# A change to a kernel

A Trainium2 kernel in Tile. Each change is traced through the code before it is run; then its result is given, and at the end why.

## The inputs

From the reference program:

~~~python
D_MODEL = 2048
BATCH = 1
SEQ = 256
DEPTH = 1
GRID_W = 64
WIN_H = 8
WIN_W = 16
Q_BLOCK = 128
HEAD_DIM = 128
NA_WIDTH = D_MODEL // 2
NA_HEADS = NA_WIDTH // HEAD_DIM
SSM_WIDTH = D_MODEL // 4
SSM_CH = 16
SSM_GROUPS = SSM_WIDTH // SSM_CH
SSM_STATE = 64
MEM_WIDTH = D_MODEL // 4
MEM_HEADS = 4
MEM_HEAD_DIM = MEM_WIDTH // MEM_HEADS
N_MEM = 256
MIX_WIDTH = NA_WIDTH + SSM_WIDTH + MEM_WIDTH
IN_WIDTH = 3 * NA_WIDTH + SSM_WIDTH + MEM_WIDTH
D_FF = 4 * D_MODEL
EPS = 1e-6
DT_MIN = 1e-3
DT_MAX = 1e-1
LAM_RE_MAX = -1e-4
kernel_name = "hybrid_natten_s5_memory_block"
_first_inputs = setup_inputs
_narrow_inputs = setup_inputs
~~~

The reference program's inputs, by name, type and shape:

~~~text
x: float32 [1, 256, 2048]
mem: float32 [1, 256, 2048]
norm_mix_pre: float32 [1, 2048]
w_in: float32 [1, 2048, 4096]
na_rpb: float32 [1, 8, 15, 31]
ssm_lam_re: float32 [1, 2, 32, 64]
ssm_lam_im: float32 [1, 2, 32, 64]
ssm_log_dt: float32 [1, 2, 32]
ssm_b_re: float32 [1, 2, 32, 64, 16]
ssm_b_im: float32 [1, 2, 32, 64, 16]
ssm_c_re: float32 [1, 2, 32, 16, 64]
ssm_c_im: float32 [1, 2, 32, 16, 64]
ssm_d: float32 [1, 32, 16]
w_glu: float32 [1, 512, 512]
b_glu: float32 [1, 512]
mem_norm: float32 [1, 2048]
w_mem_kv: float32 [1, 2048, 1024]
out_norm_na: float32 [1, 1024]
out_norm_ssm: float32 [1, 512]
out_norm_mem: float32 [1, 512]
w_out: float32 [1, 2048, 2048]
norm_mix_post: float32 [1, 2048]
norm_mlp_pre: float32 [1, 2048]
w_ff1: float32 [1, 2048, 8192]
w_ff2: float32 [1, 8192, 2048]
norm_mlp_post: float32 [1, 2048]
~~~

## The kernel

This version passes the check below. Parts that the changes do not touch are left out, as marked.

~~~python
import math
from contextlib import ExitStack
import numpy as np
import concourse.bass as bass
import concourse.tile as tile
from concourse import mybir
from concourse._compat import with_exitstack
from concourse.masks import make_identity
F32 = mybir.dt.float32
F32R = mybir.dt.float32r
I32 = mybir.dt.int32
AF = mybir.ActivationFunctionType
ALU = mybir.AluOpType
AX = mybir.AxisListType
PSUM = bass.MemoryType.PSUM
S = 256
D = 2048
KT = D // 128
DFF = 4 * D
GRID_W = 64
WIN_H = 8
WIN_W = 16
NAH = 8
# ... lines 24 to 29 stand in the diff
G1 = 6
HALF = DFF // 2 // 128
LASTK = 12
MARGIN = 200.0
MARGIN1 = 1200.0
NORM_ACT = 0
SH_V = 1e9
SH_G = 500.0
BACK_V, BACK_G, BACK_A = 2600.0, 4000.0, 2200.0
WARM0, WARM1 = 7, 10
GLU_AT = 1
V_PRE, V_MEM, V_NA, V_SSM, V_MO, V_POST, V_MLP, V_BGLU, V_D, NV = 0, 16, 32, 40, 44, 48, 64, 80, 84, 88
def plan():
    p = []
    def k_outer(m, cols, rows=KT):
        for k in range(rows):
            p.extend((m, k, c) for c in cols)
    def out_outer(m, cols, ks):
        for c in cols:
# ... lines 49 to 51 left out
    for cols in (range(4), range(4, 8)):
        for k in range(KT - 2, KT):
            p.extend(("w_mem_kv", k, c) for c in cols)
# ... lines 55 to 76 left out
def stream(mats):
    p = plan()
    out = np.empty((len(p) // CH, 128, CH, 128), np.float32)
    flat = {n: w.reshape(w.shape[0] // 128, 128, w.shape[1] // 128, 128) for n, w in mats.items()}
    for i, (m, k, c) in enumerate(p):
        out[i // CH, :, i % CH, :] = flat[m][k, :, c, :]
    return out.reshape(len(p) // CH, 128, CH * 128)
@with_exitstack
def hybrid_kernel(ctx: ExitStack, tc: tile.TileContext, A: dict, out: bass.AP, dbg=None):
    nc = tc.nc
    ctx.enter_context(tc.manual_schedule())
    mult, add, sub = ALU.mult, ALU.add, ALU.subtract
    clk = dict(V=0.0, G=0.0, A=0.0, E=0.0)
    chain = [None, 0.0]
    def book(e, cost):
        t = max(clk[e], clk["E"])
# ... lines 93 to 97 left out
    class Engine:
        def __init__(self, e, raw):
            self.e, self.raw = e, raw
        def __getattr__(self, name):
            f = getattr(self.raw, name)
            e = self.e
            def call(o, *a, **kw):
# ... lines 105 to 107 left out
                if e == "E":
# ... lines 109 to 117 left out
                elif e == "A":
# ... lines 119 to 127 left out
    V, G, ACT, PE = (Engine(e, r) for e, r in zip("VGAE", (nc.vector, nc.gpsimd, nc.scalar, nc.tensor)))
    const = ctx.enter_context(tc.tile_pool(name="const", bufs=1))
    wpool = ctx.enter_context(tc.tile_pool(name="wpool", bufs=3))
    small = ctx.enter_context(tc.tile_pool(name="small", bufs=4))
    ps = ctx.enter_context(tc.tile_pool(name="ps", bufs=1, space=PSUM))
    def acc():
        return ps.tile([128, 512], F32, name="acc", tag="bank", bufs=6)
    def att():
        return ps.tile([128, 512], F32, name="att", tag="bank", bufs=6)
    def big():
        return ps.tile([128, 1024], F32, name="big", tag="big", bufs=1)
    def tt(eng, o, a, b, op):
        eng.tensor_tensor(o, a, b, op=op)
    def stt(o, a, s, b, op0, op1):
        V.scalar_tensor_tensor(o, a, s, b, op0=op0, op1=op1)
    def ts(o, a, s1, op0, s2=None, op1=None, eng=None):
        if op1 is None:
            (eng or V).tensor_scalar(o, a, s1, None, op0=op0)
        else:
            (eng or V).tensor_scalar(o, a, s1, s2, op0=op0, op1=op1)
    def act(o, i, f=AF.Copy, **kw):
        ACT.activation(o, i, f, **kw)
# ... lines 150 to 156 stand in the diff
    nc.scalar.dma_start(vecs, A["vecs"])
    dummy = small.tile([128, 2], F32, name="dummy", bufs=1)
    act(dummy, BD[:, 0, 0:2], AF.Exp)
    lam = const.tile([128, 3, 32], F32, name="lam")
    nc.scalar.dma_start(lam, A["lam"])
    def keep_warm(p, n):
        for _ in range(n):
            PE.matmul(p[:, 0:128], BD[:, 0, :], BD[:, 1, :], start=True, stop=True, skip_group_check=True)
    keep_warm(acc(), WARM0)
    ident = const.tile([128, 128], F32, name="ident")
    make_identity(nc, ident)
    ones = const.tile([128, 2], F32, name="ones")
# ... lines 169 to 174 stand in the diff
    BACK = dict(V=BACK_V, G=BACK_G, A=BACK_A)
    def spawn(gen, pri=1, uses="VA", after=None):
        i = sum(1 for t in tasks if t[0] <= pri)
        tasks.insert(i, [pri, gen, clk[after] + MARGIN + MARGIN1 if after else clk["E"], uses])
        return gen
    def live(gen):
        return any(t[1] is gen for t in tasks)
    def step(t):
        chain[:] = ["", clk["E"]]
        try:
            more = next(t[1])
            t[2] = clk["E"] if more or not chain[0] else chain[1] + (MARGIN1 if t[0] <= 1 else 0.0)
# ... lines 187 to 191 left out
    def tick():
        for t in list(tasks):
            more = t[2] <= clk["E"]
            while more and all(clk[e] - clk["E"] < BACK[e] for e in t[3]):
                more = step(t)
    def drain(g):
        while live(g):
            me = next(t for t in tasks if t[1] is g)
            was = dict(clk)
            clk["E"] = max(clk["E"], me[2])
            step(me)
            if clk == was:
# ... lines 204 to 206 left out
                if clk == was:
                    clk["E"] += 500.0
    def after(ns):
        t = clk["E"] + ns
        while clk["E"] < t:
            yield
    def wait_for(g):
        while live(g):
            yield
    wsrc = A["w"]
# ... lines 217 to 222 left out
    class W:
        raw = {}
# ... lines 225 to 231 left out
    def w_dma(upto):
        while W.nd <= min(upto, NCHUNK - 1):
            c = W.nd
            for f in before_dma.pop(c, ()):
                f()
            W.raw[c] = wpool.tile([128, CH * 128], F32, name="wraw", tag="wraw", bufs=3)
            for a, b in zip(cuts(c), cuts(c)[1:]):
                nc.sync.dma_start(W.raw[c][:, a:b], wsrc[c][:, a:b])
            W.nd += 1
    def conv_high(c):
# ... lines 242 to 245 left out
        W.con[c] = tuple((hold[0] if keep else wpool).tile([128, CH * 128], F32R, name=n, tag=n, bufs=keep or 3)
                         for n in ("wh", "wl"))
        if c:
            act(W.con[c][0], W.raw[c])
    def conv_low(c):
        h, l = W.con[c]
        r = W.raw.pop(c)
        for a, b in zip(cuts(c), cuts(c)[1:]):
            if c == 0:
                act(h[:, a:b], r[:, a:b])
            tt(V, l[:, a:b], r[:, a:b], h[:, a:b].bitcast(F32), sub)
        W.end[c] = max(clk["A"], clk["V"])
        w_dma(c + PREF)
    def w_conv(upto):
        while W.nv <= min(upto, NCHUNK - 1):
            conv_high(W.nv)
            conv_low(W.nv)
            W.nv += 1
    def take(n):
        if W.pos == CH:
            if W.cur >= 0:
                del W.con[W.cur]
            W.cur += 1
            W.pos = 0
            w_conv(min(W.cur + AHEAD + max(0, min(4, W.cur + 11 - NCHUNK)), W.cap))
            if W.cur > 0:
                tick()
        elif W.pos == CH // 2:
            tick()
        h, l = W.con[W.cur]
        clk["E"] = max(clk["E"], W.end[W.cur])
        a, b = W.pos * 128, (W.pos + n) * 128
        W.pos += n
        return h[:, a:b], l[:, a:b]
    def mm3(o, wh, wl, xh, xl, start, stop):
        PE.matmul(o, wh, xh, start=start, stop=False, skip_group_check=True)
        PE.matmul(o, wh, xl, start=False, stop=False, skip_group_check=True)
        PE.matmul(o, wl, xh, start=False, stop=stop, skip_group_check=True)
    def mm_tok(o, fh, fl, wh, wl, start, stop):
        PE.matmul(o, fh, wh, start=start, stop=False, skip_group_check=True)
        PE.matmul(o, fh, wl, start=False, stop=False, skip_group_check=True)
        PE.matmul(o, fl, wh, start=False, stop=stop, skip_group_check=True)
    def rms(srcs, inv, name, bank=att, bcast=True, root=None, copy=True):
        v = small.tile([128, 2], F32, name="rv", tag="rv")
        if isinstance(srcs, list):
            p = bank()
            for i, s in enumerate(srcs):
                for t in range(2):
                    PE.matmul(p[:, t:t + 1], s[:, t * 128:(t + 1) * 128], ones[:, 0:1], start=(i == 0 and t == 0),
                              stop=(i == len(srcs) - 1), skip_group_check=True)
            ts(v, p[:, 0:2], inv, mult, EPS, add)
        else:
            V.tensor_reduce(v, srcs, axis=AX.X, op=add)
            ts(v, v, inv, mult, EPS, add)
        r = const.tile([128, 2], F32, name="rs_" + name)
# ... lines 301 to 307 left out
        for t in range(2):
            PE.matmul(p[:, 256 + t * 128:256 + (t + 1) * 128], r[:, t:t + 1].to_broadcast([128, 128]), ident,
                      start=True, stop=True, skip_group_check=True)
        if not copy:
            return r, p[:, 256:512]
        b = const.tile([128, 256], F32, name="rb_" + name, tag="rb", bufs=3)
# ... lines 314 to 316 left out
    def run(g):
        while True:
# ... lines 319 to 322 left out
    def rsqrt(r, v):
# ... lines 324 to 326 left out
        ts(h, v.bitcast(I32), 1, ALU.logical_shift_right)
        ts(y.bitcast(I32), h, -1.0, mult, 1597463007.0, add)
        ts(v, v, 0.5, mult)
        for i in range(3):
            tt(V, t, y, y, mult)
            stt(t, t, 1.0 if i < 2 else -1.0, v, mult, mult)
            stt(r if i == 2 else y, t, -1.5 if i < 2 else 1.5, y, add, mult)
    def rsqrt_pool(r, v):
# ... lines 335 to 337 left out
        tt(G, y, v, mhalf[:, 0:n], ALU.pow)
        tt(V, t, y, y, mult)
        stt(t, t, -0.5, v, mult, mult)
        stt(r, t, 1.5, y, add, mult)
# ... lines 342 to 344 left out
    a2 = A2.enter_context(tc.tile_pool(name="a2", bufs=1, side="right"))
# ... lines 346 to 349 left out
    def x_in(k0, k1):
        q = k0 // 8
        if q not in xst:
            xst[q] = a2.tile([128, 8, 256], F32, name="xst", tag="AB", bufs=2)
        nc.sync.dma_start(xst[q][:, k0 - 8 * q:k1 - 8 * q, :], A["xT"][:, k0:k1, :])
    def m_in(q):
        mst[q] = a1.tile([128, 4, 256], F32, name="mst", tag="xst", bufs=2)
        nc.sync.dma_start(mst[q], A["memT"][:, 4 * q:4 * q + 4, :])
    def sumsq(name, src, eng=None, **kw):
        if name not in sums:
            sums[name] = a1.tile([128, 256], F32, name="sum_" + name, tag="sums", bufs=2)
            act(sums[name], src, AF.Square, **kw)
            return
        q = a1.tile([128, 256], F32, name="sq", tag="sq", bufs=2)
        act(q, src, AF.Square, **kw)
        tt(G, sums[name], sums[name], q, add)
    def x_prep(k):
        src = xst[k // 8][:, k % 8, :]
        split(xH[:, k, :], xL[:, k, :], src, col(V_PRE, k))
    tokst, part = {}, {}
    TOK = D // 2
    def tok_in(name, i):
        tokst[name, i] = a1.tile([128, TOK], F32, name="tokst", tag="v", bufs=2)
        t, h = i // 2, i % 2
        nc.sync.dma_start(tokst[name, i], A[name][:, t, h * TOK:(h + 1) * TOK])
# ... lines 375 to 381 left out
    def m_prep(k):
        src = mst[k // 4][:, k % 4, :]
        m = a1.tile([128, 2, 256], F32R, name="memS", tag="asb", bufs=4)
        memS[k] = m
        split(m[:, 0, :], m[:, 1, :], src, col(V_MEM, k))
    def at(table, c, f, *a):
        table.setdefault(c, []).append(lambda: f(*a))
# ... lines 389 to 393 left out
            at(before_dma, c, x_in, k, k + 2)
        at(before_conv, c, x_prep, k)
        at(before_conv, 16 + k, m_prep, k)
    for q in range(4):
        at(before_dma, 10 + 2 * q if q < 2 else 14 + 4 * q, m_in, q)
        at(before_dma, 6 + 2 * q, tok_in, "xt", q)
        at(before_conv, 8 + 2 * q, tok_sum, "xt", q)
        at(before_dma, 16 + 2 * q, tok_in, "mt", q)
        at(before_conv, 18 + 2 * q, tok_sum, "mt", q)
# ... lines 403 to 410 stand in the diff
        lam_ops.append(lambda: ts(o, a, s1, op0, s2, op1, eng=G))
    def gt(o, a, b, op):
        lam_ops.append(lambda: tt(G, o, a, b, op))
    def horner(p, x, cs):
        gs(p, x, cs[0], mult, cs[1], add)
        for c in cs[2:]:
            gt(p, p, x, mult)
            gs(p, p, c, add, 1.0, mult)
    def nearest(k, x, f):
        gs(k, x, f, mult, 12582912.0, add)
        gs(k, k, -12582912.0, add, 1.0, mult)
    def minus(r, x, k, parts, t):
        for i, c in enumerate(parts):
            gs(t, k, -c, mult, 0.0, add)
            gt(r, x if i == 0 else r, t, add)
    def exp32(o, x):
        t, n, r = s32("t"), s32("k"), s32("r")
        ni = small.tile([128, 32], I32, name="eni", tag="eni", bufs=1)
        gs(o, x, 88.0, ALU.min, -87.0, ALU.max)
        nearest(n, o, 1.4426950408889634)
        minus(r, o, n, (0.693359375, -2.12194440054690583e-4), t)
        gs(ni, n, 127.0, add, 8388608.0, mult)
        horner(t, r, [1.0 / math.factorial(i) for i in range(7, 0, -1)] + [1.0])
        gt(o, t, ni.bitcast(F32), mult)
    lam_ops = []
    def lam_list():
        LR, LI, LD = lam[:, 0, :], lam[:, 1, :], lam[:, 2, :]
        dt, mag = s32("dt"), s32("mag")
        exp32(dt, LD)
        gs(lr, LR, LAM_RE_MAX, ALU.min, 3.0e38, ALU.min)
        gt(mag, lr, dt, mult)
        exp32(mag, mag)
        gt(th, LI, dt, mult)
        k, r, y, sn, cs, t = s32("k"), s32("r"), s32("y"), s32("sn"), s32("cs"), s32("t")
        q, c, s = s32("q"), s32("c"), s32("s")
        nearest(k, th, 2 / math.pi)
        minus(r, th, k, (1.5703125, 4.837512969970703125e-4, math.pi / 2 - 1.5703125 - 4.837512969970703125e-4), t)
# ... lines 448 to 451 left out
        gt(sn, t, r, add)
        horner(cs, y, [(-1.0) ** i / math.factorial(2 * i) for i in range(6, 0, -1)] + [1.0])
        nearest(q, k, 0.25)
        gs(t, q, -4.0, mult, 0.0, add)
        gt(k, k, t, add)
        gt(q, k, k, mult)
        gs(y, q, 1.0, ALU.is_equal, 1.0, mult)
        gt(k, k, y, mult)
        gs(y, q, 0.0, ALU.is_equal, 1.0, mult)
        gs(q, q, 4.0, ALU.is_equal, 1.0, mult)
        gt(y, y, q, sub)
        gt(c, cs, y, mult)
        gt(t, sn, k, mult)
        gt(c, c, t, sub)
        gt(s, sn, y, mult)
        gt(t, cs, k, mult)
# ... lines 468 to 474 stand in the diff
        gt(den, den, t, add)
        lam_ops.append(lambda: V.reciprocal(den, den))
        gs(r, lbr, -1.0, add, 1.0, mult)
        gt(a, r, lr, mult)
        gt(b, lbi, LI, mult)
        gt(a, a, b, add)
        gt(cfr, a, den, mult)
        gt(a, lbi, lr, mult)
        gt(b, r, LI, mult)
# ... lines 484 to 655 stand in the diff
        act(t, t, AF.Tanh, scale=math.sqrt(2.0 / math.pi))
        yield
        stt(yg[:, ut, :], t, 1.0, y, add, mult)
        if dbg:
# ... lines 660 to 700 stand in the diff
        yHL["H"] = a2.tile([128, 4, 256], F32R, name="yH", tag="AB", bufs=2)
        yHL["L"] = a2.tile([128, 4, 256], F32R, name="yL", tag="AB", bufs=2)
        half = const.tile([128, 1], F32, name="half")
        V.memset(half, 0.5)
        for ut in range(4):
            split(yHL["H"][:, ut, :], yHL["L"][:, ut, :], yg[:, ut, :], half)
            yield True
    def att_task(qk, vt, bias, hl, name, gcol):
        q, k = qk[:, 0, :], qk[:, 1, :]
        p = att()
        for t in range(2):
            PE.matmul(p[:, t * 256:(t + 1) * 256], q[:, t * 128:(t + 1) * 128], k, start=True, stop=True,
                      skip_group_check=True)
        P = a1.tile([128, 2, 256], F32, name="P", tag="asb", bufs=4)
        Pf = P.rearrange("p a b -> p (a b)")
        if bias is None:
            ts(Pf, p, -SCALE, mult)
        else:
            stt(Pf, p, -SCALE, bias.rearrange("p a b -> p (a b)"), mult, sub)
        mn = small.tile([128, 2], F32, name="mn", tag="mn")
        sm = small.tile([128, 2], F32, name="sm", tag="sm")
        V.tensor_reduce(mn, P, axis=AX.X, op=ALU.min)
        for t in range(2):
            act(P[:, t, :], P[:, t, :], AF.Exp, bias=mn[:, t:t + 1], scale=-1.0, accum_out=sm[:, t:t + 1])
        yield
        V.reciprocal(sm, sm)
        for t in range(2):
            if NORM_ACT:
                act(P[:, t, :], P[:, t, :], AF.Copy, scale=sm[:, t:t + 1])
            else:
                ts(P[:, t, :], P[:, t, :], sm[:, t:t + 1], mult)
        yield
        p = att()
        for kt in range(2):
            for t in range(2):
                PE.transpose(p[:, kt * 256 + t * 128:kt * 256 + (t + 1) * 128], P[:, t, kt * 128:(kt + 1) * 128],
                             ident)
# ... lines 738 to 740 left out
        p = att()
        for kt in range(2):
            PE.matmul(p[:, 0:256], vt[:, kt, :], PT[:, kt, :], start=(kt == 0), stop=(kt == 1),
                      skip_group_check=True)
        if gcol is None:
            act(hl, p[:, 0:256])
        else:
            split(hl[0], hl[1], p[:, 0:256], gcol)
        sumsq(name, p[:, 0:256])
# ... lines 750 to 761 stand in the diff
        st_rx["t"], st_rx["b"] = yield from rms(part["xt"], 1.0 / D, "x")
    pu = big()
    pq = [att(), att()]
    def g0out(o):
        return pu[:, o * 256:(o + 1) * 256] if o < 4 else pq[(o - 4) // 2][:, (o % 2) * 256:(o % 2) * 256 + 256]
    for k in range(KT):
        if k == 13:
            rx = spawn(rx_task(), pri=1)
        for o in range(8):
            wh, wl = take(1)
            mm3(g0out(o), wh, wl, xH[:, k, :], xL[:, k, :], start=(k == 0 and o % 2 == 0), stop=(k == KT - 1))
    qkm = a1.tile([128, MEMH, 2, 256], F32, name="qkm")
    drain(rx)
    def g0_evac():
        b = st_rx["b"]
        tt(V, uT, pu.rearrange("p (a b) -> p a b", a=4), b[:, None, :].to_broadcast([128, 4, 256]), mult)
        for j in range(2):
            tt(V, qkm[:, 2 * j:2 * j + 2, 0, :], pq[j].rearrange("p (a b) -> p a b", a=2),
# ... lines 780 to 789 stand in the diff
            if q == 1:
                yield
        ssm_done.append(1)
        if dbg:
            dbg("uT", uT.rearrange("p a b -> p (a b)"))
        yield
    ge = spawn(g0_evac(), pri=1)
    def rm_task():
        st_rx["mt"], st_rx["mb"] = yield from rms(part["mt"], 1.0 / D, "m")
# ... lines 799 to 806 left out
    def mem_v(k):
        wh, wl = take(4)
        m = memS[k]
        for t in range(2):
            s = slice(t * 128, (t + 1) * 128)
            mm_tok(pv[t], m[:, 0, s], m[:, 1, s], wh, wl, start=(k == 0), stop=(k == KT - 1))
    for k in range(KT):
        if k == 12:
            rm = spawn(rm_task(), pri=1)
# ... lines 816 to 829 left out
    for j in range(2):
        tt(V, qkm[:, 2 * j:2 * j + 2, 1, :], pk[j].rearrange("p (a b) -> p a b", a=2),
           st_rx["mb"][:, None, :].to_broadcast([128, 2, 256]), mult)
    for t in range(2):
        act(vm[:, t, :], pv[t], AF.Copy, scale=st_rx["mt"][:, t:t + 1])
    def mem_task():
        for h in range(MEMH):
            yield from att_task(qkm[:, h], vm[:, :, h * 128:(h + 1) * 128], None, (mixm[:, 0, h, :], mixm[:, 1, h, :]),
                                "mo", col(V_MO, h))
        st_rx["mo"], _ = yield from rms([sums["mo"]], 1.0 / 512, "mo", bcast=False)
    mt = spawn(mem_task(), pri=1, after="V")
    naT = []
    biasT = {}
    def load_bias(h):
        biasT[h] = a1.tile([128, 2, 256], F32, name="bias", tag="xst", bufs=2)
        nc.sync.dma_start(biasT[h], A["bias"][h])
    for g in range(2):
        pv2 = [acc(), acc()]
        for k in range(KT):
            wh, wl = take(4)
            for t in range(2):
                s = slice(t * 128, (t + 1) * 128)
                mm_tok(pv2[t], xH[:, k, s], xL[:, k, s], wh, wl, start=(k == 0), stop=(k == KT - 1))
        vt = a1.tile([128, 2, 512], F32, name="v", tag="v", bufs=2)
        for t in range(2):
            act(vt[:, t, :], pv2[t], AF.Copy, scale=rsX[:, t:t + 1])
        for h in range(4 * g, 4 * g + 4):
# ... lines 857 to 864 left out
            tt(V, qk, pp.rearrange("p (a b) -> p a b", a=2), rbX[:, None, :].to_broadcast([128, 2, 256]), mult)
            hh = h % 4
            naT.append(spawn(att_task(qk, vt[:, :, hh * 128:(hh + 1) * 128], biasT[h], yna[:, h, :], "na", None),
                             pri=1, after="V"))
    drain(mt)
    acc1 = a1.tile([128, 2, D], F32, name="acc1", tag="x16", bufs=2)
    mixn = a1.tile([128, 2, NAH, 256], F32R, name="mixn", tag="x16", bufs=2)
    def na_fin():
        for h in range(NAH):
            yield from wait_for(naT[h])
            split(mixn[:, 0, h, :], mixn[:, 1, h, :], yna[:, h, :], col(V_NA, h))
            yield
    def na_rms():
        yield from wait_for(nf)
        st_rx["na"], _ = yield from rms([sums["na"]], 1.0 / 1024, "na", bcast=False)
    nf = spawn(na_fin(), pri=1)
    nr = spawn(na_rms(), pri=1)
    def out_group(mh, ml, n):
        po = [acc(), acc()]
        for k in range(n):
            wh, wl = take(4)
            for t in range(2):
                s = slice(t * 128, (t + 1) * 128)
                mm_tok(po[t], mh[:, k, s], ml[:, k, s], wh, wl, start=(k == 0), stop=(k == n - 1))
        return po
    def quarter(o):
        return slice(o * 512, (o + 1) * 512)
    for o in range(4):
        po = out_group(mixm[:, 0], mixm[:, 1], 4)
        for t in range(2):
            act(acc1[:, t, quarter(o)], po[t], AF.Copy, scale=st_rx["mo"][:, t:t + 1])
    drain(nf)
    mixs = {}
    def glu():
        yH, yL = yHL["H"], yHL["L"]
# ... lines 900 to 913 left out
                t = a2.tile([128, 256], F32, name="gt", tag="gt", bufs=1)
# ... lines 915 to 923 left out
        return spawn(fin(), pri=0)
    def post1(o, po):
        yield from wait_for(nr)
# ... lines 927 to 977 left out
    pt = []
# ... lines 979 to 981 left out
    W.cap = W.cur + 2
# ... lines 983 to 986 left out
    for t, c, _ in parts:
# ... lines 988 to 1001 left out
    V.tensor_reduce(v1, s1, axis=AX.X, op=add)
# ... lines 1003 to 1032 left out
    def ff1(p, wh, wl, k, start, stop):
        PE.matmul(p[:, 0:512], wh, hs[:, k].rearrange("p a b -> p (a b)"), start=start, stop=False,
                  skip_group_check=True)
# ... lines 1036 to 1047 left out
    W.cap = NCHUNK
# ... lines 1049 to 1072 left out
    C = ExitStack()
# ... lines 1074 to 1078 left out
    def load_g3(o):
        g3t[o] = cp.tile([128, 512], F32, name="g3", tag="g3", bufs=2)
        nc.sync.dma_start(g3t[o], A["g3"][:, o * 512:(o + 1) * 512].to_broadcast([128, 512]))
    fs = small.tile([128, 2, 4], F32, name="fs", bufs=1)
    def f_evac(p, o):
# ... lines 1084 to 1086 left out
        stt(f, r, 0.0, r, ALU.max, mult)
        yield
        act(fH[:, o, :], f)
        tt(V, fL[:, o, :], f, fH[:, o, :].bitcast(F32), sub)
    def g1_evac():
        for o in range(G1):
            yield from f_evac(pg[o], o)
            yield
    s3 = small.tile([128, 2, 4], F32, name="s3", bufs=1)
    def x1_task():
# ... lines 1097 to 1101 left out
        V.tensor_reduce(vb, s3, axis=AX.X, op=add)
        ts(vb, vb, 1.0 / D, mult, EPS, add)
# ... lines 1104 to 1106 left out
    def fin_pre():
        load_g3(3)
        tt(V, r22, rt, rt, mult)
        stt(r24, r22, 1.0 / D, r22, mult, mult)
        V.tensor_reduce(vb, fs[:, :, 0:3], axis=AX.X, op=add)
        tt(V, vb, vb, r24, mult)
        ts(vb, vb, EPS, add)
    def fin(t, p):
        s = slice(t, t + 1)
        f, q = (cp.tile([128, 512], F32, name=n, tag=n, bufs=2) for n in ("fr", "ff"))
        act(q, p, AF.Square, accum_out=fs[:, t, 3:4])
        stt(v[:, s], fs[:, t, 3:4], r24[:, s], vb[:, s], mult, add)
        tt(V, f, p, g3t[3], mult)
        tt(G, y[:, s], v[:, s], mhalf[:, s], ALU.pow)
        tt(V, tn[:, s], y[:, s], y[:, s], mult)
        stt(tn[:, s], tn[:, s], -0.5, v[:, s], mult, mult)
        tt(G, y[:, s], y[:, s], r22[:, s], mult)
        stt(r[:, s], tn[:, s], 1.5, y[:, s], add, mult)
        c = slice(512, 1024)
        act(facc[:, t, c], facc[:, t, c], AF.Copy, scale=r[:, s])
        tt(G, facc[:, t, c], facc[:, t, c], x1[:, t, c], add)
        for o in (0, 2, 3, 1):
            c = slice(o * 512, (o + 1) * 512)
            if o != 1:
                stt(facc[:, t, c], facc[:, t, c] if o < 3 else f, r[:, s], x1[:, t, c], mult, add)
            nc.sync.dma_start(out[t, :, c], facc[:, t, c])
    fe = []
    ge = spawn(g1_evac(), 2)
    for half in range(2):
        o0 = G1 if half == 0 else 0
        for o in range(o0, HALF):
            if half == 0 and o == o0 + 10:
# ... lines 1139 to 1145 left out
            fe.append(spawn(f_evac(pp, o), 1))
        drain(fe[-1])
        if half == 0:
            xt = spawn(x1_task(), 3, "VA")
        else:
            drain(xt)
            B.close()
            E = ExitStack()
            hold.append(E.enter_context(tc.tile_pool(name="hp", bufs=1, side="right")))
        for o in range(4):
            if o < 3:
                po = [acc(), acc()]
            else:
                if half == 0:
                    plast = [big()[:, 0:512], acc()]
# ... lines 1161 to 1165 left out
            for k in range(HALF):
                wh, wl = take(4)
                for t in range(2):
# ... lines 1169 to 1171 left out
                    s = slice(t * 128, (t + 1) * 128)
                    mm_tok(po[t], fH[:, k, s], fL[:, k, s], wh, wl, start=(s0 and k == 0), stop=(s1 and k == HALF - 1))
            c = slice(o * 512, (o + 1) * 512)
# ... lines 1175 to 1181 left out
            if o < 3:
                for t in range(2):
                    if half == 0:
                        act(facc[:, t, c], po[t])
                    else:
                        tt(V, facc[:, t, c], po[t], facc[:, t, c], add)
                        q = cp.tile([128, 512], F32, name="ff", tag="ff", bufs=2)
                        act(q, facc[:, t, c], AF.Square, accum_out=fs[:, t, o:o + 1])
                        tt(G, facc[:, t, c], facc[:, t, c], g3t[o][:, :], mult)
        if half == 0:
            fH = cp.tile([128, HALF, 256], F32R, name="fH", tag="fH")
            fL = cp.tile([128, HALF, 256], F32R, name="fL", tag="fL")
# ... lines 1194 to 1200 stand in the diff
    def fmajor(a):
        return np.ascontiguousarray(a.T.reshape(KT, 128, a.shape[0]).transpose(1, 0, 2))
    def cols(v):
        return v.reshape(-1, 128).T
    A = {}
    A["w"] = stream({n: f(n) for n in ("w_in", "w_mem_kv", "w_glu", "w_out", "w_ff1", "w_ff2")})
    A["xT"] = fmajor(I["x"][0][PERM])
    A["memT"] = fmajor(I["mem"][0])
    A["vecs"] = np.ascontiguousarray(np.concatenate(
        [cols(f(n)) for n in ("norm_mix_pre", "mem_norm", "out_norm_na", "out_norm_ssm", "out_norm_mem",
                              "norm_mix_post", "norm_mlp_pre", "b_glu")] + [cols(f("ssm_d").reshape(-1))], axis=1))
    A["xt"] = np.ascontiguousarray(I["x"][0][PERM].reshape(2, 128, D).transpose(1, 0, 2))
    A["mt"] = np.ascontiguousarray(I["mem"][0].reshape(2, 128, D).transpose(1, 0, 2))
    A["post"] = np.ascontiguousarray(f("norm_mix_post").reshape(1, D))
    A["g3"] = np.ascontiguousarray(f("norm_mlp_post").reshape(1, D))
    def per_state(v):
        return v.reshape(2, 4, 4, 2, 64).transpose(3, 4, 1, 0, 2).reshape(128, 32)
# ... lines 1218 to 1235 stand in the diff
    r, c = t // GRID_W, t % GRID_W
    r0, c0 = np.clip(r - kh // 2, 0, rows - kh), np.clip(c - kw // 2, 0, GRID_W - kw)
    inside = ((r[None] >= r0[:, None]) & (r[None] < r0[:, None] + kh)
              & (c[None] >= c0[:, None]) & (c[None] < c0[:, None] + kw))
    dr = np.clip(r[None] - r[:, None] + WIN_H - 1, 0, 2 * WIN_H - 2)
    dc = np.clip(c[None] - c[:, None] + WIN_W - 1, 0, 2 * WIN_W - 2)
    b = np.where(inside[None], f("na_rpb")[:, dr, dc], np.float32(MASKED))
    b = b[:, PERM][:, :, PERM].reshape(NAH, 2, 128, S).transpose(0, 2, 1, 3)
    A["bias"] = np.ascontiguousarray(b.astype(np.float32, copy=False))
    return A
def kernel(**inputs):
    import concourse.bacc as bacc
    from concourse.bass_utils import run_bass_kernel_spmd
    arrays = {f"in_{k}_dram": v for k, v in arrange(inputs).items()}
    nc = bacc.Bacc("TRN2", target_bir_lowering=False, num_devices=1)
    A = {k[3:-5]: nc.dram_tensor(k, v.shape, mybir.dt.from_np(v.dtype), kind="ExternalInput").ap()
         for k, v in arrays.items()}
    out = nc.dram_tensor("out_0_dram", (2, 128, D), F32, kind="ExternalOutput").ap()
    with tile.TileContext(nc) as tc:
# ... lines 1255 to 1258 stand in the diff
~~~

## The check

Each version is built for the chip and then run in the instruction-level simulator with its race detector on. The run must end, and the outputs must be finite and agree with the reference within bounds. A version can fail by a data race, a semaphore race, a deadlock, NaN or inf, wrong values, a read of memory that it has not written, or a refusal by the build. The simulator fills memory that was never written with NaN and refuses most reads of bytes that still belong to an earlier tile. Tile gives a tile its slot at its first write; tiles of one tag take their slots in the order in which the code first writes them, while other ready work may be reordered; a deadlock over slots is found when the kernel is built. The race detector takes semaphore waits and drains, with what follows from them, as order. Queue order serves between TensorE's matmuls and transposes, except in the row-tile case below; on another engine it does not order a compute instruction's write after an earlier compute instruction's read, whatever the distance. It also counts as data races, when nothing orders them, two engines on one PSUM bank and 32-partition quadrant, reads included; two matmuls from different row tiles of one tiling mode into one bank and quadrant; and two Pool instructions in which different Q7 cores both read or both write the same 16 partitions, the cores being counted from each operand's start partition. A wait on an engine's compute instruction covers its earlier compute instructions. Most reads of SBUF or PSUM bytes last written under another tensor's name are refused, padding included.

## Change 1, to the kernel above

~~~diff
--- before.py
+++ after.py
@@ -24,6 +24,8 @@
 MEMH = 4
 EPS = 1e-6
 LAM_RE_MAX = -1e-4
+NB = S // 4
+LEV = 6
 SCALE = 128 ** -0.5
 MASKED = -3.0e38
 CH = 8
@@ -150,7 +152,7 @@
     def split(h, l, src, g):
         act(h, src, AF.Copy, scale=g)
         stt(l, src, g, h.bitcast(F32), mult, sub)
-    BD2 = const.tile([128, 2, 2, 128], F32, name="BD2")
+    BD2 = const.tile([128, 2, 7, 128], F32, name="BD2")
     V.memset(BD2.rearrange("p a b c -> p (a b c)"), 0.0)
     BD = BD2[:, 0]
     vecs = const.tile([128, NV], F32, name="vecs")
@@ -169,6 +171,8 @@
     G.memset(ones, 1.0)
     mhalf = const.tile([128, 2], F32, name="mhalf")
     G.memset(mhalf, -0.5)
+    pmask = const.tile([128, 2], F32, name="pmask")
+    V.tensor_reduce(pmask, ident.rearrange("p (a j c) -> p j a c", a=4, j=2), axis=AX.XY, op=add)
     def col(base, i=0):
         return vecs[:, base + i:base + i + 1]
     tasks = []
@@ -403,8 +407,8 @@
     n32 = [0]
     def t32(name):
         return const.tile([128, 32], F32, name=name)
-    lr, th, r2, lbr, lbi, cfr, cfi = (t32(n) for n in ("lr", "th", "r2", "lbr", "lbi", "cfr", "cfi"))
-    pw = const.tile([128, 7, 2, 32], F32, name="pw")
+    lr, th, lbr, lbi, cfr, cfi = (t32(n) for n in ("lr", "th", "lbr", "lbi", "cfr", "cfi"))
+    pw = a2.tile([128, LEV, 3, 32], F32, name="pw")
     def s32(name):
         return small.tile([128, 32], F32, name=name, tag=name, bufs=1)
     def gs(o, a, s1, op0, s2, op1):
@@ -468,7 +472,6 @@
         gt(s, s, t, add)
         gt(lbr, mag, c, mult)
         gt(lbi, mag, s, mult)
-        gt(r2, mag, mag, mult)
         den, a, b = k, q, sn
         gt(den, lr, lr, mult)
         gt(t, LI, LI, mult)
@@ -484,172 +487,161 @@
         gt(a, a, b, sub)
         gt(cfi, a, den, mult)
         lam_ops.append(lambda: lam_done.append(1))
-        pc, psn = c, s
-        for l in range(7):
-            a, b = pw[:, l, 0, :], pw[:, l, 1, :]
+        pc, psn = lbr, lbi
+        for l in range(-1, LEV):
+            a, b = (cs, sn) if l < 0 else (pw[:, l, 2, :], pw[:, l, 1, :])
             gt(t, psn, psn, mult)
             gt(a, pc, pc, mult)
             gt(a, a, t, sub)
             gt(b, pc, psn, mult)
             gt(b, b, b, add)
-            if l == 0:
-                gt(k, a, a, mult)
-                gt(t, b, b, mult)
-                gt(k, k, t, add)
-                gs(k, k, -0.5, mult, 1.5, add)
-                gt(a, a, k, mult)
-                gt(b, b, k, mult)
+            if l >= 0:
+                gs(pw[:, l, 0, :], b, -1.0, mult, 0.0, add)
             pc, psn = a, b
+        lam_ops.append(lambda: pw_done.append(1))
     def lam_task():
         lam_list()
         for f in lam_ops:
             f()
             if clk["G"] > clk["E"] + 1600.0:
                 yield
-    def idx(ut, d):
-        return slice(ut * 8 + d * 4, ut * 8 + d * 4 + 4)
-    W1BUFS = 1
-    W1, W1T, CC, TAB, HH = {}, {}, {}, {}, {}
-    TABOK, units = set(), []
-    def bc4(x, d, ut):
-        return x[:, idx(ut, d)][:, :, None].to_broadcast([128, 4, 32])
+    W0, CC, XS = {}, {}, {}
+    def bcd(x, u0, n, k):
+        return x[:, 8 * u0:8 * (u0 + n)][:, None, :, None].to_broadcast([128, 2, 8 * n, k])
+    uT = a2.tile([128, 4, 256], F32, name="uT")
+    U4 = a2.tile([128, 16, NB], F32, name="U4")
+    wx = a2.tile([128, 8, 4, 2, 16], F32, name="wx")
+    V.memset(wx.rearrange("p n l j b -> p (n l j b)"), 0.0)
     def prep_b(ut):
-        w = W1[ut] = a2.tile([128, 2, 2, 4, 64], F32, name="W1", tag="W1", bufs=W1BUFS)
-        nc.sync.dma_start(w, A["b"][:, ut])
+        W0[ut] = a2.tile([128, 2, 2, 4, 2, 16], F32, name="W0", tag="W0", bufs=2)
+        raw = W0[ut].rearrange("p d c q j b -> p (d c q j b)")[:, 0:256]
+        nc.sync.dma_start(raw, A["b"][:, ut])
+        w = a2.tile([128, 2, 2, 4, 4, 16], F32, name="W", tag="W", bufs=1)
         yield from after(6000.0)
+        par = a2.tile([128, 4, 2, 2, 4], F32, name="par", tag="par", bufs=1)
+        for i, x in enumerate((cfr, cfi, lbr, lbi)):
+            act(par[:, i], x[:, 8 * ut:8 * ut + 8].rearrange("p (d q) -> p d q", d=2)[:, :, None, :]
+                .to_broadcast([128, 2, 2, 4]))
+        for l in range(4):
+            o = w[:, :, :, :, l, :]
+            src = (w[:, :, :, :, l - 1, :].rearrange("p d c q b -> p (d c q) b") if l
+                   else raw.rearrange("p (n b) -> p n b", b=16))
+            r_, i_ = (par[:, 2 * min(l, 1) + i].rearrange("p d c q -> p (d c q)")[:, :, None].to_broadcast([128, 16, 16])
+                      for i in range(2))
+            t = a2.tile([128, 2, 2, 4, 16], F32, name="pt", tag="pt", bufs=1)
+            tt(V, t.rearrange("p d c q b -> p (d c q) b"), src, i_, mult)
+            tt(V, o.rearrange("p d c q b -> p (d c q) b"), src, r_, mult)
+            tt(V, o[:, :, 0], o[:, :, 0], t[:, :, 1], sub)
+            tt(V, o[:, :, 1], o[:, :, 1], t[:, :, 0], add)
+            yield True
+        yield
+        act(W0[ut].rearrange("p d c q j b -> p (d c q) j b"),
+            w[:, :, :, :, 0, :].rearrange("p d c q b -> p (d c q) b")[:, :, None, :].to_broadcast([128, 16, 2, 16]))
+        wt = a2.tile([128, 2, 2, 4, 128], F32, name="W1T", tag="W1T", bufs=1)
         for d in range(2):
-            ob = w[:, d, :, :, 32:64] if d == 0 else w[:, d, :, :, 0:32]
-            ol = w[:, d, :, :, 0:32] if d == 0 else w[:, d, :, :, 32:64]
-            t = a2.tile([128, 2, 4, 32], F32, name="pt", tag="pt", bufs=1)
-            for (o, s, r_, i_) in ((ob, ob, cfr, cfi), (ol, ob, lbr, lbi)):
-                tt(V, t, s, bc4(i_, d, ut)[:, None].to_broadcast([128, 2, 4, 32]), mult)
-                tt(V, o, s, bc4(r_, d, ut)[:, None].to_broadcast([128, 2, 4, 32]), mult)
-                tt(V, o[:, 0], o[:, 0], t[:, 1], sub)
-                tt(V, o[:, 1], o[:, 1], t[:, 0], add)
-                yield True
-        yield
-        wt = W1T[ut] = a2.tile([128, 2, 2, 2, 128], F32, name="W1T", tag="W1T", bufs=2)
+            for j in range(2):
+                h = slice(64 * j, 64 * j + 64)
+                act(wx[h, :, ::-1 if d == 0 else 1, j, :], w[h, d].rearrange("p c q l b -> p (c q) l b"))
+            yield
+            for c in range(2):
+                p = att()
+                for q in range(4):
+                    PE.transpose(p[:, q * 128:(q + 1) * 128], wx[:, 4 * c + q].rearrange("p l j b -> p (l j b)"), ident)
+                act(wt[:, d, c].rearrange("p q m -> p (q m)"), p)
+            yield
+        yield from until(lambda: ssm_done)
+        if ut % 2 == 0:
+            XS[ut // 2] = a2.tile([128, 2, 16, NB], F32, name="XS", tag="AB", bufs=2)
         for d in range(2):
             p = att()
+            X = p.rearrange("p (c q m) -> p c q m", c=2, q=4)
             for c in range(2):
-                for h in range(2):
-                    PE.transpose(p[:, (2 * c + h) * 128:(2 * c + h + 1) * 128],
-                                 w[:, d, c, 2 * h:2 * h + 2, :].rearrange("p a b -> p (a b)"), ident)
-            act(wt[:, d].rearrange("p a b c -> p (a b c)"), p)
+                for q in range(4):
+                    PE.matmul(X[:, c, q, :], wt[:, d, c, q, :], U4[:, 4 * ut + q, :], start=True, stop=True,
+                              skip_group_check=True)
+            c0 = 8 * (ut % 2) + 4 * d
+            o = XS[ut // 2][:, :, c0:c0 + 4, :]
+            act(o[:, :, :, ::-1] if d else o, X)
             yield
+        xs_done.add(ut)
     def prep_c(ut):
-        cc = CC[ut] = a2.tile([128, 2, 2, 2, 4, 32], F32, name="CC", tag="CC", bufs=2)
-        nc.sync.dma_start(cc[:, :, 0], A["c"][:, ut])
+        cc = CC[ut] = a2.tile([128, 4, 2, 8, 32], F32, name="CC", tag="CC", bufs=2)
+        nc.sync.dma_start(cc[:, 0], A["c"][:, ut])
         yield from after(6000.0)
-        for d in range(2):
-            C, L = cc[:, d, 0], cc[:, d, 1]
-            ts(C[:, 1], C[:, 1], -1.0, mult, 0.0, add, eng=G)
-            t = a2.tile([128, 2, 4, 32], F32, name="pt2", tag="pt2", bufs=1)
-            tt(G, t, C, bc4(lbi, d, ut)[:, None].to_broadcast([128, 2, 4, 32]), mult)
-            tt(G, L, C, bc4(lbr, d, ut)[:, None].to_broadcast([128, 2, 4, 32]), mult)
+        act(cc[:, 0, 1], cc[:, 0, 1], AF.Copy, scale=-1.0)
+        for l in range(1, 4):
+            C, L = cc[:, l - 1], cc[:, l]
+            t = a2.tile([128, 2, 8, 32], F32, name="ps", tag="ps", bufs=1)
+            tt(G, t, C, bcd(lbi, ut, 1, 32), mult)
+            tt(G, L, C, bcd(lbr, ut, 1, 32), mult)
             tt(G, L[:, 0], L[:, 0], t[:, 1], add)
             tt(G, L[:, 1], L[:, 1], t[:, 0], sub)
-            yield d == 0
+            yield True
+        yield
     def k0(ut):
         p = att()
-        w, cc = W1[ut], CC[ut]
+        cc = CC[ut]
         for d in range(2):
             for q in range(4):
-                b = (32, 64) if d == 0 else (0, 32)
                 for c in range(2):
-                    PE.matmul(p[32 * q:32 * q + 32, d * 32:d * 32 + 32], w[:, d, c, q, b[0]:b[1]],
-                              cc[:, d, 0, c, q, :], start=(c == 0), stop=(c == 1), skip_group_check=True,
+                    PE.matmul(p[32 * q:32 * q + 32, 96 * d:96 * d + 96],
+                              W0[ut][:, d, c, q].rearrange("p j b -> p (j b)"),
+                              cc[:, 0:3, c, 4 * d + q, :], start=(c == 0), stop=(c == 1), skip_group_check=True,
                               tile_position=(0, 32 * q))
         BD = BD2[:, ut % 2]
         for q in range(4):
             r = slice(32 * q, 32 * q + 32)
-            act(BD[r, :, r], p[r, 0:64].rearrange("p (a b) -> p a b", a=2))
-        stt(BD, ident[:, None, :].to_broadcast([128, 2, 128]), col(V_D, ut), BD, mult, add)
-    def table(ut, d):
-        T = TAB[ut, d] = a2.tile([128, 2, 4, 128], F32, name="tab", tag="tab", bufs=2)
-        t = a2.tile([128, 2, 4, 64], F32, name="tabt", tag="tabt", bufs=1)
-        G.memset(T[:, 0, :, 0:1], 1.0)
-        G.memset(T[:, 1, :, 0:1], 0.0)
-        for l in range(7):
-            k = 1 << l
-            def p(c):
-                return pw[:, l, c, idx(ut, d)][:, None, :, None].to_broadcast([128, 2, 4, k])
-            E, O = T[:, :, :, 0:k], T[:, :, :, k:2 * k]
-            tt(G, t[:, :, :, 0:k], E, p(1), mult)
-            tt(G, O, E, p(0), mult)
-            tt(G, O[:, 0], O[:, 0], t[:, 1, :, 0:k], sub)
-            tt(G, O[:, 1], O[:, 1], t[:, 0, :, 0:k], add)
-            if l >= 3:
-                yield True
-        yield
-        TABOK.add((ut, d))
-    uT = a2.tile([128, 4, 256], F32, name="uT")
-    U2 = a2.tile([128, 8, 128], F32, name="U2")
-    def unit(ut, d):
-        X = big()
-        X5 = X.rearrange("p (h c s m) -> p h c s m", h=2, c=2, s=2)
-        for c in range(2):
-            for q in range(4):
-                h = 64 * (q % 2)
-                PE.matmul(X5[:, q % 2, c, q // 2, :], W1T[ut][h:h + 64, d, c, q // 2, :], U2[h:h + 64, 2 * ut + q // 2, :],
-                          start=True, stop=True, skip_group_check=True)
-        T = TAB[ut, d]
-        AB = a2.tile([128, 2, 2, 512], F32, name="AB", tag="AB", bufs=2)
-        a, b = AB[:, 0], AB[:, 1]
-        a4 = a.rearrange("p c (q m) -> p c q m", q=4)
-        b4 = b.rearrange("p c (q m) -> p c q m", q=4)
-        for c in range(2):
-            Xc = X5[:, :, c].rearrange("p h s m -> p s h m")
-            tt(V, a4[:, c].rearrange("p (s h) m -> p s h m", s=2), Xc,
-               T[:, 0].rearrange("p (s h) m -> p s h m", s=2), mult)
-            tt(V, b4[:, c].rearrange("p (s h) m -> p s h m", s=2), Xc,
-               T[:, 1].rearrange("p (s h) m -> p s h m", s=2), mult)
-        big_free.append(1)
-        yield
-        tt(V, a[:, 0], a[:, 0], b[:, 1], add if d == 0 else sub)
-        tt(V, a[:, 1], a[:, 1], b[:, 0], sub if d == 0 else add)
-        for q in range(4):
-            i = ut * 8 + d * 4 + q
-            for c in range(2):
-                z = a[:, c, q * 128:(q + 1) * 128]
-                if d:
-                    z = z[:, ::-1]
-                V.tensor_tensor_scan(z, r2[:, i:i + 1].to_broadcast([128, 128]), z, 0.0, op0=mult, op1=add)
-            if q in (0, 2):
-                yield True
-        yield
-        n = 2 * ut + d
-        yield from until(lambda: n < 2 or n - 2 in h_free)
-        Hd = HH[ut, d] = a2.tile([128, 2, 4, 128], F32, name="H", tag="H", bufs=2)
-        tt(V, Hd, a4, T[:, 0][:, None].to_broadcast([128, 2, 4, 128]), mult)
-        tt(G, b4, a4, T[:, 1][:, None].to_broadcast([128, 2, 4, 128]), mult)
-        units.append(1)
-        tt(G, Hd[:, 0], Hd[:, 0], b4[:, 1], sub if d == 0 else add)
-        tt(G, Hd[:, 1], Hd[:, 1], b4[:, 0], add if d == 0 else sub)
-        yield
-    yg = a2.tile([128, 4, 256], F32, name="yg")
+            for j in range(2):
+                act(BD[r, 0:6, 32 * q + 16 * j:32 * q + 16 * j + 16],
+                    p[r, 0:192].rearrange("p (a b) -> p a b", a=6)[:, :, 16 * j:16 * j + 16], AF.Copy,
+                    scale=pmask[r, j:j + 1])
+        yield
+        tt(V, BD[:, 6, :], BD[:, 0, :], BD[:, 3, :], add)
+        stt(BD[:, 0:7:3, :], ident[:, None, :].to_broadcast([128, 3, 128]), col(V_D, ut), BD[:, 0:7:3, :], mult, add)
+    def tree(g):
+        X = XS[g]
+        cols = slice(16 * g, 16 * g + 16)
+        for up, l in [(1, l) for l in range(LEV)] + [(0, l) for l in range(LEV - 2, -1, -1)]:
+            h = 1 << l
+            d0 = 2 * h - 1 if up else 3 * h - 1
+            n = len(range(d0, NB, 2 * h))
+            dst, src = X[:, :, :, d0::2 * h], X[:, :, :, d0 - h:NB - h:2 * h]
+            t = a2.tile([128, 2, 16, NB // 2], F32, name="ps", tag="ps", bufs=1)[:, :, :, 0:n]
+            tt(G, t, src[:, ::-1], pw[:, l, 0:2, cols][:, :, :, None].to_broadcast([128, 2, 16, n]), mult)
+            tt(G, dst, dst, t, add)
+            tt(G, t, src, pw[:, l, 2, cols][:, None, :, None].to_broadcast([128, 2, 16, n]), mult)
+            tt(G, dst, dst, t, add)
+            yield True
+        yield
+    yg = uT
     yHL = {}
     def ssm_out(ut):
         p = att()
         BD = BD2[:, ut % 2]
-        for i in range(2):
-            PE.matmul(p[:, i * 128:(i + 1) * 128], BD[:, i, :], uT[:, ut, i * 128:(i + 1) * 128], start=(i == 0),
+        for n, (m, i, k, o) in enumerate(((6, 1, 2, 1), (0, 0, 1, 0), (3, 3, 1, 3), (1, 0, 2, 1), (4, 2, 2, 1),
+                                          (2, 0, 1, 2), (5, 3, 1, 1))):
+            PE.matmul(p[:, o * NB:(o + k) * NB], BD[:, m, :], uT[:, ut, i * NB:(i + k) * NB], start=(n == 0),
                       stop=False, skip_group_check=True)
-        for i in range(2):
+        H = XS[ut // 2]
+        for i in range(4):
             for d in range(2):
-                lam_c = (d == 0) == (i == 0)
+                l = (i + 1) % 4 if d == 0 else (4 - i) % 4
                 for c in range(2):
                     for q in range(4):
-                        o0, h0, n = (0, 0, 128) if not lam_c else (1, 0, 127) if d == 0 else (0, 1, 127)
-                        PE.matmul(p[32 * q:32 * q + 32, i * 128 + o0:i * 128 + o0 + n],
-                                  CC[ut][:, d, 1 if lam_c else 0, c, q, :], HH[ut, d][:, c, q, h0:h0 + n],
-                                  start=False, stop=(d == 1 and c == 1), skip_group_check=True,
+                        h = H[:, c, 8 * (ut % 2) + 4 * d + q, :]
+                        if d == 0:
+                            o0, h = (1, h[:, 0:NB - 1]) if l else (0, h)
+                        else:
+                            o0, h = (0, h[:, NB - 2::-1]) if l else (0, h[:, ::-1])
+                        n = NB - 1 if l else NB
+                        PE.matmul(p[32 * q:32 * q + 32, i * NB + o0:i * NB + o0 + n], CC[ut][:, l, c, 4 * d + q, :],
+                                  h, start=False, stop=(i == 3 and d == 1 and c == 1), skip_group_check=True,
                                   tile_position=(0, 32 * q))
-        y = a2.tile([128, 256], F32, name="gy", tag="gy", bufs=1)
+        y = yg[:, ut, :]
         t = a2.tile([128, 256], F32, name="gt", tag="gt", bufs=1)
         act(y, p[:, 0:256])
         act(t, p[:, 0:256], AF.Square)
-        h_free.update((2 * ut, 2 * ut + 1))
+        out_done.add(ut)
         yield
         ts(t, t, 0.044715, mult, 1.0, add, eng=G)
         tt(G, t, t, y, mult)
@@ -660,41 +652,33 @@
             dbg(f"y{ut}", y)
         yield
     ssm_done = []
-    def tab_task():
-        for n in range(8):
-            while n - len(units) >= 2:
-                yield
-            yield from table(n // 2, n % 2)
-    prepb, prepc, k0s, unit_end, big_free, lam_done = set(), set(), set(), set(), [], []
+    prepb, prepc, k0s, trees, out_done, xs_done, lam_done, pw_done = set(), set(), set(), set(), set(), set(), [], []
     def until(f):
         while not f():
             yield
     def prep_task():
         yield from until(lambda: lam_done)
         for ut in range(4):
-            yield from until(lambda: ut < W1BUFS or ut - W1BUFS in k0s)
+            yield from until(lambda: ut < 2 or ut - 2 in k0s)
             yield from prep_b(ut)
-            prepb.add(ut)
-    def unit_task(par):
-        for n in range(par, 8, 2):
-            ut, d = n // 2, n % 2
-            yield from until(lambda: ssm_done and ut in prepb and (ut, d) in TABOK and len(big_free) == n
-                             and n - len(units) < 2)
-            yield from unit(ut, d)
-            unit_end.add(n)
-    h_free = set()
+    def pool_task():
+        for g in range(2):
+            for ut in (2 * g, 2 * g + 1):
+                yield from until(lambda: ut < 2 or ut - 2 in out_done)
+                yield from prep_c(ut)
+                prepc.add(ut)
+            yield from until(lambda: pw_done and 2 * g in xs_done and 2 * g + 1 in xs_done)
+            yield from tree(g)
+            trees.add(g)
     def k0_task():
-        yield from until(lambda: lam_done)
         for ut in range(4):
-            yield from until(lambda: ut < 2 or 2 * ut - 4 in h_free)
-            yield from prep_c(ut)
-            yield from until(lambda: ut in prepb)
-            k0(ut)
+            yield from until(lambda: ut in prepc and ut in W0 and (ut < 2 or ut - 2 in out_done))
+            yield from k0(ut)
             k0s.add(ut)
             yield
     def ssm_task():
         for ut in range(4):
-            yield from until(lambda: 2 * ut + 1 in unit_end and ut in k0s)
+            yield from until(lambda: ut // 2 in trees and ut in k0s)
             yield from ssm_out(ut)
         yield from ssm_fin()
     def ssm_fin():
@@ -750,12 +734,10 @@
         yield
     def first():
         yield from lam_task()
-        spawn(tab_task(), 7, "G")
-        spawn(unit_task(0), 4, "VG")
-        spawn(unit_task(1), 4, "VG")
+        spawn(pool_task(), 4, "G")
     spawn(first(), 2, "G")
     spawn(prep_task(), 3, "VA")
-    spawn(k0_task(), 3, "GA")
+    spawn(k0_task(), 3, "VA")
     st = spawn(ssm_task(), 5, "GA")
     st_rx = {}
     def rx_task():
@@ -780,10 +762,10 @@
                b[:, None, :].to_broadcast([128, 2, 256]), mult)
         yield
         for q in range(4):
-            for i in range(2):
-                o = U2[64 * (q % 2) + 32 * i:64 * (q % 2) + 32 * i + 32, q // 2:8:2, :]
-                s = uT[32 * q:32 * q + 32, :, i * 128:(i + 1) * 128]
-                if i:
+            for i in range(4):
+                o = U4[32 * i:32 * i + 32, q:16:4, :]
+                s = uT[32 * q:32 * q + 32, :, i * NB:(i + 1) * NB]
+                if i % 2:
                     act(o, s)
                 else:
                     V.tensor_copy(o, s)
@@ -1194,7 +1176,7 @@
     E.close()
     X1.close()
     C.close()
-PERM = np.concatenate([np.arange(0, S, 2), np.arange(1, S, 2)])
+PERM = np.concatenate([np.arange(i, S, 4) for i in range(4)])
 def arrange(inputs):
     I = {k: np.asarray(v) for k, v in inputs.items()}
     f = lambda n: I[n][0]
@@ -1218,18 +1200,14 @@
     ldt = np.broadcast_to(f("ssm_log_dt")[:, :, None], (2, 32, 64))
     A["lam"] = np.ascontiguousarray(np.stack([per_state(f("ssm_lam_re")), per_state(f("ssm_lam_im")), per_state(ldt)],
                                              axis=1))
-    def blocks(re, im):
-        z = np.zeros((2, 64, 4, 2, 2, 4, 2, 16), np.float32)
-        for c, a in enumerate((re, im)):
-            a = a.reshape(2, 4, 4, 2, 64, 16).transpose(3, 4, 1, 0, 2, 5)
-            for j in range(2):
-                z[j, :, :, :, c, :, j, :] = a[j]
-        return z.reshape(128, 4, 2, 2, 4, 32)
-    b = blocks(f("ssm_b_re"), f("ssm_b_im"))
-    A["b"] = np.zeros((128, 4, 2, 2, 4, 64), np.float32)
-    A["b"][:, :, 0, :, :, 32:] = b[:, :, 0]
-    A["b"][:, :, 1, :, :, :32] = b[:, :, 1]
-    A["c"] = blocks(f("ssm_c_re").transpose(0, 1, 3, 2), f("ssm_c_im").transpose(0, 1, 3, 2))
+    def blocks(re, im, axis):
+        return np.stack([a.reshape(2, 4, 4, 2, 64, 16).transpose(3, 4, 1, 0, 2, 5).reshape(128, 4, 2, 4, 16)
+                         for a in (re, im)], axis=axis)
+    A["b"] = np.ascontiguousarray(blocks(f("ssm_b_re"), f("ssm_b_im"), 3).reshape(128, 4, 256))
+    c = blocks(f("ssm_c_re").transpose(0, 1, 3, 2), f("ssm_c_im").transpose(0, 1, 3, 2), 2).reshape(128, 4, 2, 8, 16)
+    A["c"] = np.zeros((128, 4, 2, 8, 32), np.float32)
+    for j in range(2):
+        A["c"][64 * j:64 * j + 64, ..., 16 * j:16 * j + 16] = c[64 * j:64 * j + 64]
     rows = S // GRID_W
     kh, kw = min(WIN_H, rows), WIN_W
     t = np.arange(S)
@@ -1255,4 +1233,4 @@
         hybrid_kernel(tc, A, out)
     r = run_bass_kernel_spmd(nc, [arrays], core_ids=[0])
     y = np.asarray(r.results[0]["out_0_dram"])
-    return np.ascontiguousarray(y.transpose(1, 0, 2)).reshape(1, S, D)
+    return np.ascontiguousarray(y.reshape(4, NB, D).transpose(1, 0, 2)).reshape(1, S, D)
~~~

### Trace

1. Hunks in order.
- Constants `NB=64`, `LEV=6`.
- `BD2` grows to [128,2,7,128].
- `pmask` is new, reduced from `ident`.
- `r2` goes; `pw` moves to `a2` as [128,6,3,32].
- The power loop runs from l=-1 and sets `pw_done`.
- `prep_b`, `prep_c` and `k0` are rewritten; `tree` replaces tables, units and scan. Tags `W0`(2), `W`, `par`, `pt`, `W1T`(1), `AB`(2), `CC`(2), `ps`(1).
- `yg = uT`; `ssm_out` works in four phases.
- Tasks: `pool_task` is new, and the gates are `out_done`, `xs_done`, `trees`.
- U4 is filled from uT; PERM, the host layouts and the output unpermute change.

2. `pmask`: ident columns split as 4 x 2 x 16, reduced over a and c, give 1 where (p%32)//16 == j. Shape [128,2] matches. G writes `ident` and V reads it; Tile orders that.

3. Powers. l=-1 gives (cs,sn)=λ². l=0 gives λ⁴ in pw[0], and l=5 gives λ^128. `pw[:, l, 0, :]` is -im, slot 1 im, slot 2 re. The outputs never alias pc or psn. `cfr` and `cfi` are finished before `sn` and `cs` are overwritten. Correct.

4. `prep_b` layout. The host stacks c at axis 3, giving d,c,q,b: 2·2·4·16=256, which is `raw`. For l=0 the factors are par 0,1 (cfr,cfi); for l=1..3 they are par 2,3 (lbr,lbi). `o[:, :, 0]` and `t[:, :, 1]` are both [128,2,4,16]. With d=0, `wx` phase i holds λ^(3-i)B; with d=1, λ^iB. The other j columns stay zero from the memset. After the transpose, rows are (phase,j,b), matching `U4[32*i:32*i+32, q:16:4, :]`. Each PSUM tile is 512 floats, one bank.

5. Tree by hand. Up l=0: dst 1,3..63 and src 0,2..62, 32 each. l=5: dst 63, src 31. Down l=4: dst 47, src 31. l=0: dst 2..62, src 1..61, 31 each, inside the 32-wide `ps`. The reversed src against (-im, im) gives re -= im·src_im and im += im·src_re. `dst` and `src` are disjoint positions. All Pool operands start at partition 0, so each core keeps its own 16 partitions. The multiplier at h is (λ⁴)^h. A correct inclusive scan.

6. `ssm_out`. d=0: l=(i+1)%4; i=3 uses H directly, the rest use block m-1 at offset 1. d=1: l=(4-i)%4; i=0 direct, the rest use `h[:, NB-2::-1]`, stored 62..0, which is blocks 1..63. Local terms: m=6 serves phases 1,2 with lag zero both ways; m=0 phase 0; m=3 phase 3; 1,4 are lag one; 2,5 lag two. Every required pair is present once. D is added to slots 0,3,6 after slot 6 is summed, so once each. `start` stands only on the first matmul and clears the bank's bits; later matmuls overwrite clear columns and add on set ones, as the Trainium skill's PSUM page describes. All matmuls have K=128, so no differing row tiles.

7. `k0`: lhsT has B in both j halves, and rhs C is zero outside its j. Row copy j' times column j is kept only for j'=j by `scale=pmask[r, j:j+1]`. p[r,0:192] is 6 x 32. The second d's start in a quadrant clears bits of a finished group only, and data remain. Correct.

8. `prep_c`: slot c=1 holds -Cim. L0 = Cre·lbr + (-Cim)·lbi and L1 = (-Cim)·lbr - Cre·lbi. Right signs. Host index 4d+q agrees.

9. Does `yg = uT` destroy input? The matmuls of ut read uT[:,ut] before `act(y, ...)`; U4 was copied before `ssm_done`, which gates X. Other ut slices are untouched.

10. Slots. AB: xst0, xst1, XS0, XS1, yH, yL, at most 8192 bytes each. XS0 is written after `ssm_done`, and yH follows all of `ssm_out`. CC(2) is issued after out_done 0, BD2 likewise. W0(2) is issued after k0s 0. Cycle search: tree 0 needs xs 0,1; these need `ssm_done` only. k0(1) needs prepc 1, which precedes tree 0. prep_b(3) needs k0s 1. No cycle.

11. Is W0 complete when `k0` reads it? The gate is `ut in prepc and ut in W0`, but `W0[ut]` enters the dictionary at the start of `prep_b`, before `raw` is expanded; the second half is written only by the later act. For ut=0: prep_b starts at `lam_done`, waits 6000, then 16 V ops. prep_c(0) starts after the roughly 41 power operations, waits 6000, then does 12 Pool products and sums. It is later by a good margin.

12. For ut=1: prep_b(0) stays in `until(lambda: ssm_done)`, so W0[1] appears only after the g0 evacuation. Its act follows 6000 ns plus V work. If prepc already held 1 then, `k0(1)` would be emitted at once and read the unwritten half. The pool side: lam is some 110 small Pool operations, then the powers, then two prep_c, each 6000 ns plus 12 operations of 512 elements. At the GPSIMD page's 2.2 ns per element these are about 1.1 µs each, some 20 µs per prep_c. That places prepc 1 near 80 µs; g0 ends near 50 to 60 µs, and W0[1] is expanded near 70 µs. Safe on this estimate, but `book` is left out, so it is not proven.

13. For ut=2,3: prepc 2 comes after tree 0 and out_done 0, tens of microseconds after W0[2] is expanded. W0[3] follows k0s 1 and prep_b(2), also ahead of prepc 3.

14. Space. const: BD2 +5120, pw -1792, r2 -128, pmask small: about +3.2 KiB. a2: W +4096, par +256, CC +8192, ps +4096, wx +4096, pw +2304, less pt2 1024, tab 8192, tabt 2048, H 8192, yg 4096, gy 1024: -1536. Net growth under 2 KiB while a2 lives; the total cannot be formed from printed lines.

15. Output: PERM places token 4m+i at 64i+m; reshape(4,NB,D).transpose(1,0,2) inverts it. The bias uses the same PERM.

16. Weighing: arithmetic, layouts, slots and waits close. The riskiest new access is k0(1)'s read of W0[1], held only by Pool being slower than the expansion; were it early, unwritten bytes would be read. The forecast is a pass, with that read as the main doubt and space the second.

Verdict before the run: it passes the check (chance of passing: 64 in 100).

### Result

The version read memory that it had not written, or went out of bounds.

~~~text
RuntimeError: Attempt to read data for sbuf tensor W0_768 (id: 112) accessed memory that's uninitialized
~~~

## Trying a fix

Steps 11 and 12 found it: `W0_768` is a `W0` tile that `k0` reads because `ut in W0` holds from allocation. The repair must signal the expanding act; `prepb`, now otherwise unused, can do so without waiting for the rest of `prep_b`.

~~~diff
--- before.py
+++ after.py
@@ -538,4 +538,5 @@
         act(W0[ut].rearrange("p d c q j b -> p (d c q) j b"),
             w[:, :, :, :, 0, :].rearrange("p d c q b -> p (d c q) b")[:, :, None, :].to_broadcast([128, 16, 2, 16]))
+        prepb.add(ut)
         wt = a2.tile([128, 2, 2, 4, 128], F32, name="W1T", tag="W1T", bufs=1)
         for d in range(2):
@@ -673,5 +674,5 @@
     def k0_task():
         for ut in range(4):
-            yield from until(lambda: ut in prepc and ut in W0 and (ut < 2 or ut - 2 in out_done))
+            yield from until(lambda: ut in prepc and ut in prepb and (ut < 2 or ut - 2 in out_done))
             yield from k0(ut)
             k0s.add(ut)
~~~

`k0(ut)` can now be emitted only after the act that writes all 512 elements of `W0[ut]`, so Tile sees the write before the read. No wait cycle arises: the act needs neither `ssm_done` nor `k0s` of the same `ut`, and the slot wait on `k0s` reaches back two. No tile is added, so space is unchanged. What remains is a wrong value or race that the early stop hid; the hand-checked layouts and scan make that the smaller risk. Chance of passing: 84 in 100.

The patched version passed the check.

The run confirms the cure: `k0` now waits until the expanding act has been issued; the patched version was not run on a chip. The patch adds no excess order and gives up only the early, unsound `k0`. The forecast's "the act needs neither `ssm_done`" holds for ut=0 only: `prep_task` runs in sequence, and `prep_b(0)` waits for `ssm_done`. That wait closes no cycle.

## Why change 1 failed

Dependencies follow code order, so a read emitted before a write does not wait for it; the rule comes from the code's structure, while the message shows only the read. The old `k0_task` was protected by its wait for `ut in prepb`, added after `prep_b` ended. A chip would be harmed: wrong or stale weights enter the matmuls (not run).

The trace in hindsight. Steps 11 and 12 found the place and the mechanism; step 12 then closed it with "Safe on this estimate". The times behind it (80 µs, 50 to 60 µs, 70 µs) were not derived from printed lines. The roughly 20 µs per `prep_c` was, but from a wrong count: of its 12 Pool operations only the six products cover 512 elements, while the six on `L[:, 0]` and `L[:, 1]` cover 256. At the same rate that gives about 16 µs, so by step 12's own method `prepc` holds 1 earlier than it put it. Step 13 closed ut=2 and 3 by similar guesses, and step 11 closed ut=0 by "a good margin".

No wait in the printed code ties `prepc` for one `ut` to the expansion of that `ut`, and the diff shows `yield from until(lambda: ut in prepb)` removed with nothing equal in its place. That left the order of emission to the booked clocks, which the printed lines do not settle, and `prep_c(1)` lacks the `ssm_done` wait that delays `prep_b(1)`. Step 16 ranked this first among the doubts, yet said that the waits close and forecast a pass on a timing guess. Step 10's "these need `ssm_done` only" left out `lam_done`, for which `prep_task` waits first; that closes no cycle. The patched version replaces the guess with a wait.

To carry over. When a change replaces a "finished" flag with membership in the dictionary that holds the tile, check where the key is inserted against the last write that the reader needs. The read must be emitted after that write, by the gate or by another order that the code fixes; a reader's estimate of engine times cannot stand in for it.
